# A change to a kernel

A Trainium2 kernel in raw Bass. Each change is traced through the code before it is run; then its result is given, and at the end why.

## The inputs

From the reference program:

~~~python
D_MODEL = 1024
BATCH = 1
SEQ = 1024
DEPTH = 2
DEC_BATCH = 1
DEC_SEQ = 32
PAST_LEN = 512
CHUNK = 64
N_MIXERS = 2
N_ATT = (DEPTH + N_MIXERS - 1) // N_MIXERS
N_REC = DEPTH // N_MIXERS
EPS = 1e-6
N_HEADS = 8
ATT_WIDTH = D_MODEL
HEAD_DIM = ATT_WIDTH // N_HEADS
N_KV_HEADS = 2
GROUP = N_HEADS // N_KV_HEADS
KV_WIDTH = N_KV_HEADS * HEAD_DIM
IDX_HEADS = 8
IDX_DIM = 128
MAX_SELECT = 256
QBLK = 128
ROPE_THETA = 10000.0
ATT_SCALE = HEAD_DIM ** -0.5
IDX_SCALE = (IDX_HEADS * IDX_DIM) ** -0.5
ATT_IN = 2 * ATT_WIDTH + 2 * KV_WIDTH + IDX_HEADS * IDX_DIM + IDX_DIM + IDX_HEADS
REC_HEADS = 8
REC_DK = 128
REC_DV = D_MODEL // REC_HEADS
REC_KW = REC_HEADS * REC_DK
REC_WIDTH = REC_HEADS * REC_DV
REC_IN = 2 * REC_KW + 2 * REC_WIDTH
kernel_name = 'dsa_hgrn2_streaming_step'
_drawn_inputs = setup_inputs
def setup_inputs(seed: int = 0) -> dict:
    key = jax.random.key(seed)
    ks = jax.random.split(key, 14)
    nrm = lambda kk, shape, scale: jax.random.normal(kk, shape, jnp.float32) * scale
    return {
        'x_prompt': nrm(ks[0], (BATCH, SEQ, D_MODEL), 1.0),
        'x_sample': nrm(ks[1], (DEC_BATCH, DEC_SEQ, D_MODEL), 1.0),
        'cache_k': nrm(ks[2], (N_ATT, DEC_BATCH, PAST_LEN, N_KV_HEADS, HEAD_DIM), 1.0),
        'cache_v': nrm(ks[3], (N_ATT, DEC_BATCH, PAST_LEN, N_KV_HEADS, HEAD_DIM), 1.0),
        'cache_kidx': nrm(ks[4], (N_ATT, DEC_BATCH, PAST_LEN, IDX_DIM), 1.0),
        'state_rec': nrm(ks[5], (N_REC, DEC_BATCH, REC_HEADS, REC_DK, REC_DV), 0.3),
        'norm_w': 1.0 + nrm(ks[6], (DEPTH, D_MODEL), 0.02),
        'final_norm_w': 1.0 + nrm(ks[7], (D_MODEL,), 0.02),
        'att_w_in': nrm(ks[8], (N_ATT, D_MODEL, ATT_IN), D_MODEL ** -0.5),
        'att_w_out': nrm(ks[9], (N_ATT, ATT_WIDTH, D_MODEL), ATT_WIDTH ** -0.5),
        'rec_w_in': nrm(ks[10], (N_REC, D_MODEL, REC_IN), D_MODEL ** -0.5),
        'rec_w_out': nrm(ks[11], (N_REC, REC_WIDTH, D_MODEL), REC_WIDTH ** -0.5),
        'rec_gnorm_w': 1.0 + nrm(ks[12], (N_REC, REC_HEADS, REC_DV), 0.02),
        'rec_lb_logits': nrm(ks[13], (N_REC, REC_KW), 0.5),
    }
def setup_inputs(seed=0):
    import zlib
    import numpy as np
    out = dict(_drawn_inputs(seed))
    spreads = {}
    factors = {'state_rec': 7.621, 'final_norm_w': 2.863, 'rec_gnorm_w': 5.538}
    for name, (base, spread) in spreads.items():
        noise = np.random.default_rng([zlib.crc32(name.encode()), seed]).standard_normal(out[name].shape)
        drawn = base * np.exp(spread * noise) if base else spread * noise
        out[name] = __import__('jax').numpy.asarray(drawn.astype(out[name].dtype))
    for name, factor in factors.items():
        out[name] = (out[name] * factor).astype(out[name].dtype)
    return out
~~~

## The kernel

This version passes the check below. Parts that the changes do not touch are left out, as marked.

~~~python
from contextlib import ExitStack
import numpy as np
import concourse.bass as bass
from concourse import mybir
ALU = mybir.AluOpType
ACT = mybir.ActivationFunctionType
AX = mybir.AxisListType
F32 = mybir.dt.float32
F32R = mybir.dt.float32r
BF16 = mybir.dt.bfloat16
U32 = mybir.dt.uint32
U8 = mybir.dt.uint8
P = 128
D = 1024
KT = D // P
SEQ, DEC, PAST = 1024, 32, 512
T = SEQ + DEC
NT = (T + P - 1) // P
SAMPLE = NT - 1
CW = T // 3
EPS = 1e-6
HEADS, KVH, GROUP, HD = 8, 2, 4, 128
IH = 8
# ... lines 24 to 31 left out
VW = KVH * HD + IH
# ... lines 33 to 44 left out
def span(t):
    return slice(t * P, t * P + rows(t))
# ... lines 47 to 56 left out
BIG = KT * T * 4
def build(nc, io):
    with ExitStack() as ctx:
        def sem(name):
            return ctx.enter_context(nc.semaphore(name))
        ps = [ctx.enter_context(nc.psum_tensor(f"bank{i}", [P, 512], F32)) for i in range(4)]
        wide = ctx.enter_context(nc.psum_tensor("wide", [P, 4, 512], F32))
        space = Space(nc, (nc.sbuf_base + 31) // 32 * 32)
        ident = space("ident", [P, P])
        columns = space("columns", [P, 4, KT])
# ... lines 67 to 70 left out
        S = dict(io=io, sem=sem, ps=ps, wide=wide, ident=ident, columns=columns, half=half, stats=stats,
                 lo_at=lo_at, third_at=third_at, rest_at=rest_at)
        S["hn_hi"] = Space(nc, hi_at)("hn_hi", [P, KT, T], F32R)
        S["hn_lo"] = Space(nc, lo_at)("hn_lo", [P, KT, T], F32R)
        S["gT"] = Space(nc, third_at)("qiT_zT_gT", [P, KT, T])
        S["pT"] = Space(nc, hi_at)("pT", [P, 2, 8, GROUP, P])
        S["wf_raw"] = Space(nc, hi_at)("wf_raw", [P, KT, D])
        S["wf_lo"] = Space(nc, hi_at)("wf_lo", [P, KT, D], F32R)
        S["wf_hi"] = Space(nc, lo_at)("wf_hi", [P, KT, D], F32R)
        S["rw_raw"] = Space(nc, third_at)("rw_raw", [P, REC_SLOTS, KT, P])
        S["rw_lo"] = Space(nc, third_at)("rw_lo", [P, REC_SLOTS, KT, P], F32R)
        S["rw_hi"] = Space(nc, third_at + REC_SLOTS * KT * P * 4)("rw_hi", [P, REC_SLOTS, KT, P], F32R)
        S["rec_raw_in"] = [sem(f"rec_raw_in{i}") for i in range(REC_SLOTS)]
        S["rec_hi_done"], S["rec_lo_done"] = sem("rw_hi"), sem("rw_lo")
        S["q_dram"] = nc.dram_tensor("q_rotated", (HEADS, HD, T), F32, kind="Internal").ap()
        S["h_dram"] = nc.dram_tensor("residual", (T, D), F32, kind="Internal").ap()
        S["g_dram"] = nc.dram_tensor("gated", (RH, DV, T), F32, kind="Internal").ap()
# ... lines 88 to 96 left out
        S["wv_raw"] = Space(nc, v_at)("wv_raw", [P, KT, VW])
        S["wv_lo"] = Space(nc, v_at)("wv_lo", [P, KT, VW], F32R)
        w_at = space.at
        S["w_raw"] = space("w_raw", [P, W_SLOTS, KT, P])
        S["w_lo"] = Space(nc, w_at)("w_lo", [P, W_SLOTS, KT, P], F32R)
        S["w_hi"] = space("w_hi", [P, W_SLOTS, KT, P], F32R)
# ... lines 103 to 106 left out
        S["wo_raw"] = Space(nc, w_at)("wo_raw", [P, KT, D])
        S["wo_lo"] = Space(nc, w_at)("wo_lo", [P, KT, D], F32R)
        assert w_at + KT * D * 4 <= space.at
# ... lines 110 to 117 left out
        S["wo_hi"] = [Space(nc, at)(f"wo_hi{n}", [P, KT, 512], F32R) for n, at in enumerate((space.at, rest_at))]
# ... lines 119 to 125 left out
def split_normed(dve, S, layer, bank, g, t, tr_ready, count, hi_done, lo_done, act_hi_done=None):
# ... lines 127 to 130 left out
    hi = S["hn_hi"][:, 4 * g:4 * g + 4, span(t)]
# ... lines 132 to 137 left out
    for k in range(4):
        last = dve.scalar_tensor_tensor(S["hn_lo"][:, 4 * g + k, span(t)], x[:, k], w[:, k:k + 1],
                                        hi[:, k].bitcast(F32), ALU.mult, ALU.subtract)
    last.then_inc(lo_done, 1)
def product(pe, out, left, right):
    passes = [(l, r) for k in range(KT) for l, r in ((left[0](k), right[0](k)), (left[0](k), right[1](k)),
                                                     (left[1](k), right[0](k)))]
    for n, (l, r) in enumerate(passes):
        last = pe.matmul(out, l, r, start=n == 0, stop=n == len(passes) - 1)
    return last
def out_weights_hi(act, S, c):
    (ks, cols), n = weight_pieces()[c], c // 2
    act.copy(S["wo_hi"][n][:, ks, :], S["wo_raw"][:, ks, cols]).then_inc(S["wo_hi_done"], 1)
def out_weights_lo(engine, S, c):
    (ks, cols), n = weight_pieces()[c], c // 2
    engine.wait_ge(S["wo_hi_done"], c + 1)
    engine.tensor_tensor(S["wo_lo"][:, ks, cols], S["wo_raw"][:, ks, cols], S["wo_hi"][n][:, ks, :].bitcast(F32),
                         ALU.subtract).then_inc(S["wo_lo_done"], 1)
def split_weights_hi(act, S, c):
    slot = c % W_SLOTS
    act.wait_ge(S["raw_in"][slot], 16 * (c // W_SLOTS + 1))
    act.copy(S["w_hi"][:, slot], S["w_raw"][:, slot]).then_inc(S["w_hi_done"], 1)
def split_weights_lo(pool, S, c):
    slot = c % W_SLOTS
    pool.wait_ge(S["w_hi_done"], c + 1)
    pool.tensor_tensor(S["w_lo"][:, slot], S["w_raw"][:, slot], S["w_hi"][:, slot].bitcast(F32),
                       ALU.subtract).then_inc(S["w_lo_done"], 1)
def token_block(t):
    return (slice(T - P, T), slice(P - DEC, P)) if t == SAMPLE else (span(t), slice(0, P))
def weight_pieces():
    return [(slice(4 * g, 4 * g + 4), slice(512 * n, 512 * (n + 1))) for n in range(2) for g in range(2)]
def output_product(pe, S, g_parts, w_parts, t, n, u):
    return product(pe, S["ps"][u % 4][:], [lambda k, x=x: x[:, t % 2, k, :] for x in g_parts],
                   [lambda k, x=x: x[n][:, k, :] for x in w_parts])
def norm_stats_pool(pool, stats, half, t, squares_ready, count, pool_order, rstd_ready):
    r = rows(t)
    pool.wait_ge(squares_ready, count)
    pool.tensor_scalar(stats[0:r, 1, t:t + 1], stats[0:r, 0, t:t + 1], 1.0 / D, EPS, ALU.mult,
                       ALU.add).then_inc(pool_order, 1)
    pool.wait_ge(pool_order, t + 1)
    pool.tensor_tensor(stats[0:r, 2, t:t + 1], stats[0:r, 1, t:t + 1], half[0:r, :],
                       ALU.pow).then_inc(rstd_ready, 1)
def token_rows(io, t):
    if t == SAMPLE:
        return io["x_sample"][0]
    return io["x_prompt"][0, span(t), :]
def cached_keys(score):
    return score[:, 0:PAST // P * 384].rearrange("p (b c) -> p b c", b=PAST // P)
def project_and_attend(nc, S, space):
    swapped = space("swapped", [P, 3, CW])
    relu = space("relu", [P, 2, 512])
    S["wi"] = space("wi", [P, NT, IH])
    S["kiTs"] = space("kiT_sample", [P, KEYS_S])
    S["signs"] = space("signs", [P, D], BF16)
    S["swapped"], S["relu"] = swapped, relu
    stages = [input_norm(nc, S), attention_project(nc, S), attention(nc, S)]
    with nc.Block() as block:
        @block.sync
        def _(sp):
            for stage in stages:
                stage["sync"](sp)
        @block.tensor
        def _(pe):
            for stage in stages:
                stage["tensor"](pe)
        @block.scalar
        def _(act):
            for stage in stages:
                stage["scalar"](act)
        @block.gpsimd
        def _(pool):
            for stage in stages:
                stage["gpsimd"](pool)
        @block.vector
        def _(dve):
            for stage in stages:
                stage["vector"](dve)
def input_norm(nc, S):
    io, sem, ps, wide = S["io"], S["sem"], S["ps"], S["wide"]
    stats, half, ident, columns = S["stats"], S["half"], S["ident"], S["columns"]
    ident_in, rows_in, norm_in = sem("ident_in"), sem("rows_in"), sem("norm_in")
    x_in, wv_in = [sem(f"x_in{i}") for i in range(3)], [sem(f"wv_in{i}") for i in range(2)]
    half_ready, squares_ready, mean_ready, rstd_ready = sem("half_ready"), sem("sq0"), sem("mean0"), sem("rstd0")
    columns_ready, columns_out = sem("columns_ready"), sem("columns_out")
    xn_ready, tr_ready, hi_done, lo_done = sem("xn_ready"), sem("tr_ready"), sem("hn_hi0"), sem("hn_lo0")
    wv_hi_done, wv_lo_done, v_ready, v_read = sem("wv_hi"), sem("wv_lo"), sem("v_ready"), sem("v_read")
    S["v_read"], S["hn_lo0_done"], S["columns_out"] = v_read, lo_done, columns_out
    FIRST_WEIGHT = 3
    w_in = io["att_w_in"][0].rearrange("(k p) c -> p k c", p=P)
    space = Space(nc, S["third_at"])
    by_row = space("by_row", [4 * KT, P])
    xin = space("xin", [P, 3, D])
    xn = space("xn", [P, 2, D])
    wv_raw, wv_lo, wv_hi = S["wv_raw"], S["wv_lo"], space("wv_hi", [P, KT, VW], F32R)
    junk = S["relu"][:].rearrange("p s c -> p (s c)")
# ... lines 233 to 239 stand in the diff
                sp.wait_ge(squares_ready, t - 2)
# ... lines 241 to 246 stand in the diff
                    sp.dma_start(wv_raw[:, ks, KV:VW], w_in[:, ks, WI0:WI0 + IH]).then_inc(wv_in[g], 16)
            if t == 2:
                sp.dma_start(by_row[0:2 * KT], io["norm_w"].rearrange("l (k p) -> (l k) p", p=P)).then_inc(rows_in, 16)
                sp.dma_start(by_row[2 * KT:3 * KT], io["rec_lb_logits"].rearrange("l (k p) -> (l k) p", p=P)).then_inc(rows_in, 16)
                sp.dma_start(by_row[3 * KT:4 * KT], io["rec_gnorm_w"][0]).then_inc(rows_in, 16)
            c = t - FIRST_WEIGHT
            if 0 <= c < W_SLOTS:
                sp.dma_start(S["w_raw"][:, c], w_in[:, :, TILES[c]:TILES[c] + P]).then_inc(S["raw_in"][c], 16)
        for name in ("cos", "sin", "limits"):
            sp.dma_start(S[name][:], io[name]).then_inc(S["tables_in"], 16)
        ck = cached_keys(S["score"])
        sp.dma_start(ck[:, :, 0:256], io["cache_k"][0, 0].rearrange("(b p) h d -> p b (h d)", p=P)).then_inc(S["cache_in"], 16)
        sp.dma_start(ck[:, :, 256:384], io["cache_kidx"][0, 0].rearrange("(b p) d -> p b d", p=P)).then_inc(S["cache_in"], 16)
        sp.dma_start(S["cv"][:], io["cache_v"][0, 0].rearrange("(b p) h d -> p b (h d)", p=P)).then_inc(S["cache_in"], 16)
    def transposed(t, g):
        return ps[2 * (t % 2) + g][:].rearrange("p (k q) -> p k q", k=4)[:, :, 0:rows(t)]
    def scalar(act):
        def upper(t):
# ... lines 265 to 270 stand in the diff
            act.copy(S["v"][0:rows(t), t, :], src[:, 0:KV])
            act.mul(S["wi"][0:rows(t), t, :], src[:, KV:VW], IDX_SCALE).then_inc(v_read, 1)
        for t in range(NT):
            r = rows(t)
            act.wait_ge(x_in[t % 3], 16 * (t // 3 + 1))
            if t:
# ... lines 277 to 289 stand in the diff
                split_weights_hi(act, S, t - FIRST_WEIGHT - 2)
        upper(NT - 1)
        for t in range(NT - 3, NT):
            read_v(t)
    def gpsimd(pool):
        pool.memset(half[:], -0.5).then_inc(half_ready, 1)
        pool.wait_ge(half_ready, 1)
        for t in range(NT):
            norm_stats_pool(pool, stats, half, t, squares_ready, t + 1, mean_ready, rstd_ready)
            if 0 <= t - FIRST_WEIGHT - 2 < W_SLOTS:
                split_weights_lo(pool, S, t - FIRST_WEIGHT - 2)
    def vector(dve):
        def scale(t):
            r = rows(t)
            dve.wait_ge(rstd_ready, t + 1)
            if t >= 2:
# ... lines 306 to 331 stand in the diff
                r = rows(t)
                pe.wait_ge(xn_ready, t + 1)
                for g in range(2):
                    if t >= 2:
                        pe.wait_ge(lo_done, 2 * (t - 2) + g + 1)
                    for k in range(4):
                        kk = 4 * g + k
                        last = pe.transpose(ps[2 * (t % 2) + g][:, k * P:k * P + r], xn[0:r, t % 2, kk * P:kk * P + P],
                                            ident[0:r, 0:r])
                    last.then_inc(tr_ready, 1)
# ... lines 342 to 357 stand in the diff
    zT, kT, kiT, v, ident, q_dram = S["gT"], S["kT"], S["kiT"], S["v"], S["ident"], S["q_dram"]
    kTs, cv, score, opened = S["kTs"], S["cv"], S["score"], S["open"]
    w_in = io["att_w_in"][0].rearrange("(k p) c -> p k c", p=P)
    qiT = zT
    tiles, SLOTS = TILES, W_SLOTS
    itiles = list(range(2, NT))
    at, off = {}, 0
    for t in itiles:
        at[t] = off
        off += keys(t)
    units = []
    for c, col in enumerate(tiles):
        if col == K0 + P:
            for t in itiles:
                for piece in range((keys(t) + 511) // 512):
                    units += [("score", h, piece, t) for h in range(IH)]
        if Z0 <= col < QI0:
            units += [("gate", c, part, zT[:, (col - Z0) // P]) for part in range(3)]
        elif col < K0:
            units += [("q", c, part, col // P) for part in range(3)]
        else:
            target = kiT[:] if col == KI0 else qiT[:, (col - QI0) // P] if col >= QI0 else kT[:, (col - K0) // P]
            units += [("rope", c, part, target) for part in range(3)]
    N = len(units)
    dves = [u[0] == "rope" for u in units]
    n_act = list(range(N + 1))
    n_dve = [sum(dves[:i]) for i in range(N + 1)]
    n_rope = [sum(u[0] in ("rope", "q") for u in units[:i]) for i in range(N + 1)]
    n_q = [sum(u[0] == "q" for u in units[:i]) for i in range(N + 1)]
    n_score = [sum(u[0] == "score" for u in units[:i]) for i in range(N + 1)]
    first_score = next(i for i, u in enumerate(units) if u[0] == "score")
    last_of_tile = {u[1]: i for i, u in enumerate(units) if u[0] != "score"}
    after = {}
    for c in range(SLOTS, len(tiles)):
        after.setdefault(min(last_of_tile[c - SLOTS] + 2, last_of_tile[c - 1]), []).append(c)
    BITS, PACE = 31, 5000
    rope_last = max(i for i, u in enumerate(units) if u[0] == "rope")
    counted_after, time = {}, 0
    for i, u in enumerate(units):
        if i > rope_last:
            time += 3850
            counted_after[i] = min(BITS, time // PACE)
    first_gate = min(i for i, u in enumerate(units) if u[0] == "gate")
    rows_before = {first_gate + 3 + 3 * t: t for t in range(NT)}
    def rotated(i):
        kind, c, part, target = units[i]
        return relu[:, n_q[i] % 2, 0:CW] if kind == "q" else target[:, part * CW:(part + 1) * CW]
    const_in, cache_in, raw_in = S["tables_in"], S["cache_in"], S["raw_in"]
    cache_tr, cache_out = sem("cache_tr"), sem("cache_out")
    lo_done, v_read = S["w_lo_done"], S["v_read"]
    q_stored = [sem("q_stored0"), sem("q_stored1")]
    acc_ready = sem("acc_ready")
    act_read, dve_read = sem("act_read"), sem("dve_read")
    sin_done, cos_done, rope_done, ki_s_done = sem("sin_done"), sem("cos_done"), sem("rope_done"), sem("ki_s_done")
    scored, order = sem("scored"), sem("select_order")
    proposed, act_counted = sem("proposed"), sem("act_counted")
    k_tr, k_out, stored, open_done = sem("k_tr"), sem("k_out"), [sem("stored0"), sem("stored1")], sem("open_done")
    v_stored = sem("v_stored")
    raw, w_hi, w_lo = S["w_raw"], S["w_hi"], S["w_lo"]
    w = (w_hi, w_lo)
    counts, limits, sel, bits, marks, ranks = (S[n] for n in ("counts", "limits", "sel", "bits", "marks", "ranks"))
    cos, sin = S["cos"], S["sin"]
    swapped, relu, wi, kiTs = S["swapped"], S["relu"], S["wi"], S["kiTs"]
    NI = len(itiles)
    SIGNED = (itiles.index(6), itiles.index(7))
    signs = S["signs"]
    k_rows = ranks[:, 0:768].rearrange("p (s c) -> p s c", s=2)
    ck = cached_keys(score)
    if True:
        def sync(sp):
            def load(c):
                if c >= SLOTS:
                    sp.wait_ge(acc_ready, last_of_tile[c - SLOTS] + 1)
                sp.dma_start(raw[:, c % SLOTS], w_in[:, :, tiles[c]:tiles[c] + P]).then_inc(raw_in[c % SLOTS], 16)
            def store_q(c, parts):
                for i, (kind, tile, part, head) in enumerate(units):
                    if kind == "q" and tile == c and part in parts:
                        sp.wait_ge(rope_done, n_rope[i + 1])
                        sp.dma_start(q_dram[head, :, part * CW:(part + 1) * CW],
                                     relu[:, n_q[i] % 2, 0:CW]).then_inc(q_stored[n_q[i] % 2], 16)
# ... lines 438 to 447 left out
            for c in range(SLOTS, len(tiles) + SLOTS):
# ... lines 449 to 452 left out
                if c == SLOTS:
                    sp.wait_ge(v_read, NT)
# ... lines 455 to 467 left out
        def tensor(pe):
            def transpose_cache():
                pe.wait_ge(cache_in, 48)
                pe.wait_ge(v_read, NT)
                pe.wait_ge(S["columns_out"], 1)
                for j in range(3):
                    for b in range(PAST // P):
                        last = pe.transpose(wide[:, j, b * P:b * P + P], ck[:, b, j * P:j * P + P], ident[:])
                    last.then_inc(cache_tr, 1)
            def transpose_rows(t):
# ... lines 478 to 480 left out
                for j in range(3):
                    src = kiT[:, span(t)] if j == 2 else kT[:, j, span(t)]
                    last = pe.transpose(wide[0:rows(t), t % 2, j * P:(j + 1) * P], src, ident[:])
                last.then_inc(k_tr, 1)
            pe.wait_ge(S["hn_lo0_done"], 2 * NT)
            seen = -1
            for i, (kind, c, part, target) in enumerate(units):
# ... lines 488 to 497 left out
                if kind != "score" and c > seen:
                    seen = c
                    pe.wait_ge(lo_done, seen + 1)
                if kind in ("rope", "q", "gate"):
                    last = product(pe, bank[:, 0:CW], [lambda k, x=x: x[:, c % SLOTS, k, :] for x in w],
                                   [lambda k, x=x: x[:, k, part * CW:(part + 1) * CW] for x in hn])
                else:
# ... lines 505 to 511 left out
                    last = pe.matmul(bank[0:rows(t), 0:size], qiT[:, c, span(t)],
                                     src[:, part * size:(part + 1) * size], start=True, stop=True)
                last.then_inc(acc_ready, 1)
        def scalar(act):
            def copy_cache():
                for j in range(3):
                    act.wait_ge(cache_tr, j + 1)
                    dst = kiTs[:, 0:PAST] if j == 2 else kTs[:, j, 0:PAST]
                    act.copy(dst, wide[:, j, :]).then_inc(cache_out, 1)
            def copy_rows(t):
# ... lines 522 to 524 left out
                act.copy(k_rows[0:rows(t), t % 2, :], wide[0:rows(t), t % 2, 0:384]).then_inc(k_out, 1)
            def count_signs(step):
                act.wait_ge(proposed, step + 1)
                for i in SIGNED:
                    t = itiles[i]
                    act.activation(signs[0:rows(t), 0:keys(t)], score[0:rows(t), at[t]:at[t] + keys(t)], ACT.Sign,
                                   bias=bits[0:rows(t), (step + 1) % 2, i:i + 1].bitcast(F32), scale=-1.0,
# ... lines 532 to 534 left out
            for i, (kind, c, part, target) in enumerate(units):
# ... lines 536 to 540 left out
                if kind in ("rope", "q"):
# ... lines 542 to 544 left out
                    act.copy(swapped[0:64, r % 3, :], ps[i % 4][64:128, 0:CW])
                    last = act.copy(swapped[64:128, r % 3, :], ps[i % 4][0:64, 0:CW])
                    if kind == "q":
                        if n_q[i] >= 2:
                            act.wait_ge(q_stored[n_q[i] % 2], 16 * (n_q[i] // 2))
                        last = act.copy(rotated(i), ps[i % 4][:, 0:CW])
                    last.then_inc(act_read, 1)
                elif kind == "gate":
# ... lines 553 to 608 left out
        def vector(dve):
# ... lines 610 to 689 left out
            for i, (kind, c, part, target) in enumerate(units):
# ... lines 691 to 695 left out
                elif kind == "score":
# ... lines 697 to 699 left out
                    if s == 0:
                        dve.wait_ge(v_read, NT)
# ... lines 702 to 720 left out
def attention(nc, S):
    sem, ps, wide, pT, q_dram = S["sem"], S["ps"], S["wide"], S["pT"], S["q_dram"]
    gT, kT, v, ident = S["gT"], S["kT"], S["v"], S["ident"]
# ... lines 724 to 741 left out
    logits = wide[:].rearrange("p (s b) c -> p s (b c)", s=2)
# ... lines 743 to 756 left out
    if True:
        def sync(sp):
            for t in range(NT):
                if t == 2:
                    sp.wait_ge(logits_ready, 1)
                elif t >= 4:
# ... lines 763 to 766 left out
                if t == 3:
                    sp.wait_ge(logits_ready, 2 * HEADS)
                    for ks, cols in weight_pieces():
                        sp.dma_start(S["wo_raw"][:, ks, cols], w_out[:, ks, cols]).then_inc(wo_in, 16)
# ... lines 771 to 783 left out
        def tensor(pe):
            def multiply(i):
# ... lines 786 to 794 left out
                for a in range(0, n, 512):
                    e = min(n, a + 512)
                    last = pe.matmul(logits[0:rows(t), i % 2, a:e], queries(t)[:, h, 0:rows(t)],
                                     src[:, h // GROUP, a:e], start=True, stop=True)
                last.then_inc(logits_ready, 1)
            def transpose(i):
# ... lines 801 to 803 left out
                for u, (a, n) in enumerate(banks(i), first_bank[i]):
                    if u >= 2:
                        pe.wait_ge(pT_out, u - 1)
                    for j in range(a, a + n):
                        kr = key_rows(t, j)
                        last = pe.transpose(ps[u % 2][0:kr, (j - a) * P:(j - a) * P + r],
                                            probs[0:r, i % RING, j * P:j * P + kr], ident[0:r, 0:r])
                    last.then_inc(pT_ready, 1)
            def mix(g, quarter):
# ... lines 813 to 819 left out
                for j in range((n * quarter + 3) // 4, (n * (quarter + 1) + 3) // 4):
                    kr = key_rows(t, j)
                    src = cv[:, j] if t == SAMPLE and j < PAST // P else v[0:kr, SAMPLE if t == SAMPLE else j]
                    last = pe.matmul(ps[2 + g % 2][:, 0:4 * r].rearrange("p (g q) -> p g q", g=4),
                                     src[:, kv * HD:(kv + 1) * HD], pT[0:kr, g % 2, j, :, 0:r],
                                     start=j == 0, stop=j == n - 1)
                    if j == n - 1:
                        last.then_inc(mixed, 1)
# ... lines 828 to 839 left out
        def vector(dve):
# ... lines 841 to 846 left out
            def marking(t):
# ... lines 848 to 855 left out
                return [
# ... lines 857 to 860 left out
                    lambda: link(dve.tensor_tensor(left, limits[0:r, 0, i:i + 1], counts[0:r, i:i + 1], ALU.subtract)),
                    lambda: link(dve.tensor_tensor_scan(rank, on, on, 0.0, ALU.add, ALU.max)),
                    lambda: link(dve.scalar_tensor_tensor(rank, rank, left, on, ALU.is_le, ALU.mult)),
                    lambda: link(dve.scalar_tensor_tensor(rank, rank, 1.0, above, ALU.subtract, ALU.add)),
                    lambda: link(dve.tensor_scalar(x, rank, OFF, None, ALU.mult)),
                ]
            def shift(i):
# ... lines 868 to 872 left out
                dve.tensor_tensor_reduce(out=probs[0:r, i % RING, 0:n], in0=logits[0:r, i % 2, 0:n],
                                         in1=masks[t], scale=-ATT_SCALE, scalar=3.0e38, op0=ALU.add,
# ... lines 875 to 900 left out
        def scalar(act):
            for i in range(N + LAG):
                if i < N:
# ... lines 904 to 906 left out
                    act.activation(probs[0:r, i % RING, 0:n], probs[0:r, i % RING, 0:n], ACT.Exp, scale=-1.0,
                                   bias=low[0:r, 0, i:i + 1], accum_out=low[0:r, 1, i:i + 1]).then_inc(exp_done, 1)
                if i >= LAG:
# ... lines 910 to 913 left out
                    for u, (a, m) in enumerate(banks(i - LAG), first_bank[i - LAG]):
                        kr = key_rows(t, a)
                        act.wait_ge(pT_ready, u + 1)
                        act.copy(pT[0:kr, g % 2, a:a + m, h % 4, 0:rows(t)],
# ... lines 918 to 946 left out
def attention_out(nc, S):
    io, sem, ps, wide = S["io"], S["sem"], S["ps"], S["wide"]
    stats, half, gT, ident = S["stats"], S["half"], S["gT"], S["ident"]
# ... lines 950 to 953 left out
    tr_ready, hi_done, lo_done, stored = sem("tr1"), sem("hn_hi1"), sem("hn_lo1"), [sem("h_stored0"), sem("h_stored1")]
    space = Space(nc, S["rest_at"])
    w_hi, w_lo = S["wo_hi"], [S["wo_lo"][:, :, n * 512:(n + 1) * 512] for n in range(2)]
    space.at = S["wo_at"] + KT * D * 4
    h = space("h_rows", [P, 2, D])
    assert space.at <= S["wo_hi0_at"]
    below = Space(nc, S["rest_at"] + KT * 512 * 4)
    g_hi = below("g_hi", [P, 2, KT, P], F32R)
    g_lo = below("g_lo", [P, 2, KT, P], F32R)
# ... lines 963 to 967 left out
    if True:
# ... lines 969 to 993 left out
        def turn(pe, t):
            r = rows(t)
            pe.wait_ge(hn_scaled, t + 1)
            for g in range(2):
                if t >= 1:
                    pe.wait_ge(lo_done, 2 * (t - 1) + g + 1)
                for k in range(4):
                    kk = 4 * g + k
                    last = pe.transpose(wide[:, g, k * P:k * P + r], hn[0:r, kk * P:kk * P + P], ident[0:r, 0:r])
                last.then_inc(tr_ready, 1)
        def vector(dve):
            def transposed(t):
                for g in range(2):
                    split_normed(dve, S, 1, wide[:, g, :], g, t, tr_ready, 2 * t + g + 1, hi_done, lo_done)
            def split_lo(t):
                dve.wait_ge(g_hi_done, t + 1)
                dve.tensor_tensor(g_lo[:, t % 2], gT[:, :, token_block(t)[0]], g_hi[:, t % 2].bitcast(F32),
                                  ALU.subtract).then_inc(g_lo_done, 1)
# ... lines 1012 to 1040 left out
        def scalar(act):
            def split_hi(t):
                if t >= 2:
                    act.wait_ge(out_ready, 2 * (t - 1))
                act.copy(g_hi[:, t % 2], gT[:, :, token_block(t)[0]]).then_inc(g_hi_done, 1)
# ... lines 1046 to 1048 left out
            for t in range(NT):
# ... lines 1050 to 1052 left out
                else:
# ... lines 1054 to 1056 left out
                    for n in range(2):
                        u = 2 * t + n
                        act.wait_ge(out_ready, u + 1)
                        act.copy(rows_s[:, n * 512:(n + 1) * 512], ps[u % 4][token_block(t)[1], :]).then_inc(shifted, 1)
# ... lines 1061 to 1071 left out
    S["turn_sample"], S["hn_lo1"], S["out_read"], S["sample_read"] = lambda pe: turn(pe, SAMPLE), lo_done, h_ready, shifted
# ... lines 1073 to 1077 left out
def rec_weights_hi(act, S, c):
    slot = c % REC_SLOTS
    act.wait_ge(S["rec_raw_in"][slot], 16 * (c // REC_SLOTS + 1))
    act.copy(S["rw_hi"][:, slot], S["rw_raw"][:, slot]).then_inc(S["rec_hi_done"], 1)
def rec_weights_lo(pool, S, c):
    slot = c % REC_SLOTS
    pool.wait_ge(S["rec_hi_done"], c + 1)
    pool.tensor_tensor(S["rw_lo"][:, slot], S["rw_raw"][:, slot], S["rw_hi"][:, slot].bitcast(F32),
                       ALU.subtract).then_inc(S["rec_lo_done"], 1)
def recurrence(nc, S):
    io, sem, ps, wide, hn = S["io"], S["sem"], S["ps"], S["wide"], (S["hn_hi"], S["hn_lo"])
    g_dram, ident, columns, half = S["g_dram"], S["ident"], S["columns"], S["half"]
    SLOTS = REC_SLOTS
# ... lines 1091 to 1121 left out
    def group(g):
        return (slice(SEQ, T), slice(SAMPLE, NT), DEC) if g == 2 else (
            slice(4 * g * P, 4 * (g + 1) * P), slice(4 * g, 4 * g + 4), P)
    raw_in, lo_done = S["rec_raw_in"], S["rec_lo_done"]
# ... lines 1126 to 1140 left out
    space.at += 2 * SLOTS * KT * P * 4
# ... lines 1142 to 1175 left out
    def final_weights_lo(engine, c):
        ks, cols = weight_pieces()[c]
        engine.wait_ge(wf_hi_done, c + 1)
        engine.tensor_tensor(S["wf_lo"][:, ks, cols], S["wf_raw"][:, ks, cols],
                             S["wf_hi"][:, ks, cols].bitcast(F32), ALU.subtract).then_inc(wf_lo_done, 1)
    if True:
        def sync(sp):
# ... lines 1183 to 1192 left out
            for c, (ks, cols) in enumerate(weight_pieces()):
                sp.dma_start(S["wf_raw"][:, ks, cols], w_final[:, ks, cols]).then_inc(wf_in[c], 16)
# ... lines 1195 to 1197 left out
        def tensor(pe):
            def project(i):
# ... lines 1200 to 1202 left out
                elif i >= 2:
# ... lines 1204 to 1208 left out
                if part == 0:
                    pe.wait_ge(lo_done, c + 1)
                last = product(pe, ps[i % 4][:, 0:CW], [lambda n, x=x: x[:, c % SLOTS, n, :] for x in w],
                               [lambda n, x=x: x[:, n, part * CW:(part + 1) * CW] for x in hn])
                last.then_inc(acc_ready, 1)
            def multiply(kind, head, g, level=None):
# ... lines 1215 to 1222 left out
                for j, c in enumerate(range(cs.start, cs.stop)):
                    out = wide[0:r, i % 4, j * P:(j + 1) * P]
                    at_c = slice(c * P, c * P + r)
                    if kind == "k_T":
                        if j == 0 and g == 0:
                            pe.wait_ge(k_scaled, 8 * head + 1)
                        last = pe.transpose(out, kb[:, at_c], ident[:])
                    elif kind == "v_T":
                        if j == 0 and g == 0:
                            pe.wait_ge(acc_read, head * PER_HEAD + 9)
                        last = pe.transpose(out, vT[:, at_c], ident[:])
                    elif kind == "state":
                        if j == 0:
                            pe.wait_ge(act_read, n_act[max(at["k_T", head, g, None], at["v_T", head, g, None]) + 1])
                        last = pe.matmul(wide[:, i % 4, j * P:(j + 1) * P], kbT[0:r, c, :], v[0:r, slot, c, :],
                                         start=True, stop=True)
                    elif kind == "pairs":
# ... lines 1240 to 1244 left out
                        last = pe.matmul(out[:, 0:r], left, right, start=True, stop=True)
                    elif kind == "out":
# ... lines 1247 to 1251 left out
                        last = pe.matmul(out, pairs[0:r, c, 0:r], v[0:r, slot, c, :], start=True, stop=c == 0)
                        if c:
                            state = s0[:, slot, :] if g == 2 else states[:, c - 1, :]
                            last = pe.matmul(out, qb[:, at_c], state, start=False, stop=True)
                    else:
                        if j == 0 and g == 0:
                            pe.wait_ge(out_done, 2 * (head + 1))
                        last = pe.transpose(wide[:, i % 4, j * P:j * P + r], o[0:r, c, :], ident[0:r, 0:r])
                last.then_inc(product_ready, 1)
# ... lines 1261 to 1292 left out
        def scalar(act):
# ... lines 1294 to 1300 left out
            def read_product(kind, head, g, dst):
# ... lines 1302 to 1305 left out
                src = wide[0:r, i % 4, :].rearrange("p (c x) -> p c x", x=P)[:, 0:n]
                act.copy(dst[0:r, cs, :], src).then_inc(act_read, 1)
# ... lines 1308 to 1329 left out
            def final_weights_hi(c):
                ks, cols = weight_pieces()[c]
                act.wait_ge(wf_in[c], 16)
                act.copy(S["wf_hi"][:, ks, cols], S["wf_raw"][:, ks, cols]).then_inc(wf_hi_done, 1)
# ... lines 1334 to 1372 left out
        def gpsimd(pool):
# ... lines 1374 to 1384 left out
            for head in range(RH):
# ... lines 1386 to 1416 left out
                for c in range(2):
                    cs, r = ((slice(0, SAMPLE), P), (slice(SAMPLE, NT), DEC))[c]
# ... lines 1419 to 1431 left out
        def vector(dve):
# ... lines 1433 to 1439 left out
            dve.tensor_tensor(bound[:, 0, :], x, x, ALU.subtract).then_inc(lb_done, 1)
# ... lines 1441 to 1446 left out
            link(dve.tensor_tensor(bound[:, 4, :], bound[:, 3, :], bound[:, 3, :], ALU.subtract))
# ... lines 1448 to 1450 left out
            def gate_out(head):
                if head >= STORED:
                    dve.wait_ge(acc_ready, RH * PER_HEAD)
                for g in range(3):
# ... lines 1455 to 1459 left out
                    dve.scalar_tensor_tensor(gT[:, tokens] if head < STORED else S["gT"][:, head, tokens],
                                             wide[:, i % 4, 0:(cs.stop - cs.start) * r], columns[:, 3, head:head + 1],
                                             zT[:, head % 2, tokens], ALU.mult, ALU.mult).then_inc(dve_read, 1)
            def differences(head):
# ... lines 1464 to 1470 left out
                dve.tensor_tensor(kb[:, 0:SEQ].rearrange("p (c x) -> p c x", x=P),
                                  bc[:, :, P - 1:P].to_broadcast([P, SAMPLE, P]), bc, ALU.subtract)
                dve.tensor_tensor(kb[:, SEQ:T], b[:, T - 1:T].to_broadcast([P, DEC]), b[:, SEQ:T],
                                  ALU.subtract).then_inc(diff_ready, 1)
                for level in range(LEVELS):
# ... lines 1476 to 1482 left out
                    dve.tensor_tensor(y[:, :, 0, :], middle, x[:, :, 0, :], ALU.subtract)
                    dve.tensor_tensor(y[:, :, 1, :], x[:, :, 1, :], middle, ALU.subtract).then_inc(diff_ready, 1)
                x, y = level_view(b, 1), level_view(levels[:, LEVELS], 1)
                dve.tensor_tensor(y[:, :, 0, :], x[:, :, 0, :], x[:, :, 1, :], ALU.subtract)
                dve.tensor_tensor(y[:, :, 1, :], x[:, :, 1, :], x[:, :, 0, :], ALU.subtract).then_inc(diff_ready, 1)
# ... lines 1488 to 1508 left out
            def carry(head):
# ... lines 1510 to 1514 left out
                for g in range(3):
# ... lines 1516 to 1518 left out
                    for j, c in enumerate(range(cs.start, cs.stop)):
                        part = wide[:, i % 4, j * P:(j + 1) * P]
# ... lines 1521 to 1529 left out
                        last = dve.scalar_tensor_tensor(new, old, decay_end[:, c:c + 1], part, ALU.mult, ALU.add)
                        if c == cs.stop - 1:
                            last.then_inc(dve_read, 1)
                            dve.wait_ge(dve_read, n_dve[i + 1])
                        else:
                            link(last)
            def select_pairs(head):
                for g in range(3):
# ... lines 1538 to 1540 left out
                    part = wide[0:r, i % 4, :].rearrange("p (c x) -> p c x", x=P)[:, 0:n, 0:r]
# ... lines 1542 to 1545 left out
                for level in range(LEVELS):
                    for g in pair_groups(level):
# ... lines 1548 to 1553 left out
                        part = wide[0:r, i % 4, :].rearrange("p (c x) -> p c x", x=P)[:, 0:n, 0:r]
# ... lines 1555 to 1559 left out
            sets = ((slice(0, SAMPLE), P), (slice(SAMPLE, NT), DEC))
# ... lines 1561 to 1587 left out
def final_out(nc, S):
    io, sem, ps = S["io"], S["sem"], S["ps"]
# ... lines 1590 to 1596 left out
    g_hi = space("f_hi", [P, 2, KT, P], F32R)
    g_lo = space("f_lo", [P, 2, KT, P], F32R)
# ... lines 1599 to 1603 left out
    with nc.Block() as block:
# ... lines 1605 to 1628 left out
        def _(dve):
            def split_lo(t):
                dve.wait_ge(g_hi_done, t + 1)
                dve.tensor_tensor(g_lo[:, t % 2], gT[:, :, token_block(t)[0]], g_hi[:, t % 2].bitcast(F32),
                                  ALU.subtract).then_inc(g_lo_done, 1)
# ... lines 1634 to 1657 left out
        def _(act):
            def split_hi(t):
                if t >= 2:
                    act.wait_ge(out_ready, 2 * (t - 1))
                act.copy(g_hi[:, t % 2], gT[:, :, token_block(t)[0]]).then_inc(g_hi_done, 1)
            split_hi(0)
            for t in range(NT):
# ... lines 1665 to 1667 left out
                else:
                    for n in range(2):
                        u = 2 * t + n
                        act.wait_ge(out_ready, u + 1)
                        act.copy(rows_s[:, n * 512:(n + 1) * 512], ps[u % 4][token_block(t)[1], :]).then_inc(shifted, 1)
# ... lines 1673 to 1690 left out
def shape_constants():
# ... lines 1692 to 1707 left out
    return {"twos_mask": twos, "ident": np.eye(P, dtype=np.float32), "cos": np.concatenate([cos, cos]),
            "sin": np.concatenate([-sin, sin]), "limits": limits, "level_masks": level_masks}
def kernel(**inputs):
# ... lines 1711 to 1713 left out
    arrays, io = {}, {}
    given = {name: np.ascontiguousarray(inputs[name]) for name in INPUTS}
    given.update(shape_constants())
    for name, a in given.items():
        arrays[f"in_{name}"] = a
        io[name] = nc.dram_tensor(f"in_{name}", a.shape, mybir.dt.from_np(a.dtype), kind="ExternalInput").ap()
    for name, shape in OUTPUTS:
        io[name] = nc.dram_tensor(f"out_{name}", shape, F32, kind="ExternalOutput").ap()
# ... lines 1722 to 1724 left out
~~~

## The check

Each version is built for the chip and then run in the instruction-level simulator with its race detector on. The run must end, and the outputs must be finite and agree with the reference within bounds. A version can fail by a data race, a semaphore race, a deadlock, NaN or inf, wrong values, a read of memory that it has not written, or a refusal by the build. The simulator fills memory that was never written with NaN and refuses most reads of bytes that still belong to an earlier tile.

## Change 1, to the kernel above

~~~diff
--- before.py
+++ after.py
@@ -233,7 +233,6 @@
     norm_w = S["swapped"][:].rearrange("p s c -> p (s c)")[:, 0:D]
     KV = KVH * HD
     def sync(sp):
-        sp.dma_start(ident[:], io["ident"]).then_inc(ident_in, 16)
         for t in range(NT):
             if t >= 3:
                 sp.wait_ge(xn_ready, t - 2)
@@ -241,6 +240,7 @@
             sp.dma_start(xin[0:rows(t), t % 3, :], token_rows(io, t)).then_inc(x_in[t % 3], 16)
             if t == 0:
                 sp.dma_start(norm_w, io["norm_w"][0].partition_broadcast(P)).then_inc(norm_in, 16)
+                sp.dma_start(ident[:], io["ident"]).then_inc(ident_in, 16)
                 for g in range(2):
                     ks = slice(4 * g, 4 * g + 4)
                     sp.dma_start(wv_raw[:, ks, 0:KV], w_in[:, ks, V0:V0 + KV]).then_inc(wv_in[g], 16)
@@ -265,6 +265,10 @@
             for g in range(2):
                 act.wait_ge(tr_ready, 2 * t + g + 1)
                 act.copy(S["hn_hi"][:, 4 * g:4 * g + 4, span(t)], transposed(t, g)).then_inc(hi_done, 1)
+        def value_weights(g):
+            ks = slice(4 * g, 4 * g + 4)
+            act.wait_ge(wv_in[g], 32)
+            act.copy(wv_hi[:, ks, :], wv_raw[:, ks, :]).then_inc(wv_hi_done, 1)
         def read_v(t):
             act.wait_ge(v_ready, t + 1)
             src = wide[token_block(t)[1], 2 + t % 2, :]
@@ -277,13 +281,12 @@
                 act.wait_ge(squares_ready, t)
             act.activation(junk[0:r], xin[0:r, t % 3, :], ACT.Square,
                            accum_out=stats[0:r, 0, t:t + 1]).then_inc(squares_ready, 1)
-            if t >= 1:
+            if t == 0:
+                value_weights(0)
+                upper(0)
+                value_weights(1)
+            if t >= 2:
                 upper(t - 1)
-            if t == 1:
-                for g in range(2):
-                    ks = slice(4 * g, 4 * g + 4)
-                    act.wait_ge(wv_in[g], 32)
-                    act.copy(wv_hi[:, ks, :], wv_raw[:, ks, :]).then_inc(wv_hi_done, 1)
             if t >= 3:
                 read_v(t - 3)
             if 0 <= t - FIRST_WEIGHT - 2 < W_SLOTS:
@@ -306,26 +309,40 @@
                 dve.wait_ge(tr_ready, 2 * (t - 1))
             dve.scalar_tensor_tensor(xn[0:r, t % 2, :], xin[0:r, t % 3, :], stats[0:r, 2, t:t + 1],
                                      norm_w[0:r], ALU.mult, ALU.mult).then_inc(xn_ready, 1)
-        dve.wait_ge(norm_in, 16)
-        scale(0)
-        for t in range(NT):
-            if t + 1 < NT:
-                scale(t + 1)
+        def lower(t):
             for g in range(2):
                 dve.wait_ge(hi_done, 2 * t + g + 1)
                 at = slice(4 * g, 4 * g + 4)
                 dve.tensor_tensor(S["hn_lo"][:, at, span(t)], transposed(t, g),
                                   S["hn_hi"][:, at, span(t)].bitcast(F32), ALU.subtract).then_inc(lo_done, 1)
-            if t == 0:
-                for g in range(2):
-                    ks = slice(4 * g, 4 * g + 4)
-                    dve.wait_ge(wv_hi_done, g + 1)
-                    dve.tensor_tensor(wv_lo[:, ks, :], wv_raw[:, ks, :], wv_hi[:, ks, :].bitcast(F32),
-                                      ALU.subtract).then_inc(wv_lo_done, 1)
+        def value_weights(g):
+            ks = slice(4 * g, 4 * g + 4)
+            dve.wait_ge(wv_hi_done, g + 1)
+            dve.tensor_tensor(wv_lo[:, ks, :], wv_raw[:, ks, :], wv_hi[:, ks, :].bitcast(F32),
+                              ALU.subtract).then_inc(wv_lo_done, 1)
+        dve.wait_ge(norm_in, 16)
+        scale(0)
+        value_weights(0)
+        lower(0)
+        value_weights(1)
+        scale(1)
+        for t in range(1, NT):
+            if t + 1 < NT:
+                scale(t + 1)
+            lower(t)
             if t == 4:
                 dve.wait_ge(columns_ready, 1)
                 dve.tensor_copy(columns[:].rearrange("p l k -> p (l k)"), wide[:, 0, 0:4 * KT]).then_inc(columns_out, 1)
     def tensor(pe):
+        def values(t, g):
+            pe.wait_ge(lo_done, 2 * t + g + 1)
+            pe.wait_ge(wv_lo_done, g + 1)
+            for k in range(4 * g, 4 * g + 4):
+                for x, w in ((S["hn_hi"], wv_hi), (S["hn_hi"], wv_lo), (S["hn_lo"], wv_hi)):
+                    last = pe.matmul(wide[:, 2 + t % 2, 0:VW], x[:, k, token_block(t)[0]], w[:, k, :],
+                                     start=k == 0 and x is S["hn_hi"] and w is wv_hi,
+                                     stop=k == KT - 1 and x is S["hn_lo"])
+            return last
         pe.wait_ge(ident_in, 16)
         for t in range(NT + 1):
             if t < NT:
@@ -342,16 +359,15 @@
             if t == 4:
                 pe.wait_ge(rows_in, 48)
                 pe.transpose(wide[:, 0, 0:4 * KT], by_row[:], ident[0:4 * KT, 0:4 * KT]).then_inc(columns_ready, 1)
-            if t >= 1:
-                m = t - 1
-                pe.wait_ge(lo_done, 2 * m + 2)
-                if m == 0:
-                    pe.wait_ge(wv_lo_done, 2)
-                if m >= 2:
-                    pe.wait_ge(v_read, m - 1)
-                product(pe, wide[:, 2 + m % 2, 0:VW],
-                        [lambda k, x=x: x[:, k, token_block(m)[0]] for x in (S["hn_hi"], S["hn_lo"])],
-                        [lambda k, x=x: x[:, k, :] for x in (wv_hi, wv_lo)]).then_inc(v_ready, 1)
+            if t == 0:
+                values(0, 0)
+            elif t == 1:
+                values(0, 1).then_inc(v_ready, 1)
+            else:
+                if t >= 3:
+                    pe.wait_ge(v_read, t - 2)
+                values(t - 1, 0)
+                values(t - 1, 1).then_inc(v_ready, 1)
     return dict(sync=sync, tensor=tensor, scalar=scalar, gpsimd=gpsimd, vector=vector)
 def attention_project(nc, S):
     io, sem, ps, wide, hn = S["io"], S["sem"], S["ps"], S["wide"], (S["hn_hi"], S["hn_lo"])
~~~

### Trace

**Step 1. Hunks in order.**
- Sync: the `ident` load moves from before the loop to `t == 0`, after `norm_w`. It touches `ident` and `ident_in`.
- Scalar: `value_weights(g)` becomes a function over `wv_raw`, `wv_hi`, `wv_in[g]` and `wv_hi_done`.
- Scalar loop: trip 0 runs `value_weights(0)`, `upper(0)`, `value_weights(1)`. `upper(t - 1)` now starts at t = 2, and the block at `t == 1` is gone.
- Vector: `lower` and `value_weights` become functions. The start order is scale 0, weights 0, lower 0, weights 1, scale 1, followed by a loop from t = 1.
- Tensor: `values(t, g)` replaces `product` for V, one half of K at a time. It writes `wide[:, 2 + t % 2, 0:VW]`. Tile 0's first half runs in trip 0 and its second half in trip 1.

**Step 2. `ident`.** The only reader in this stage is the tensor engine, behind `pe.wait_ge(ident_in, 16)`, which stands before its loop. One DMA adds 16, so the count is the full one. The sync queue has no wait before trip 3 (`if t >= 3`), so the load is issued. Closed.

**Step 3. Weight halves on scalar.** Two DMAs add to `wv_in[g]`: columns 0:KV and KV:VW, 16 each. `act.wait_ge(wv_in[g], 32)` therefore means both have landed. Both are issued in sync's trip 0. `wv_hi_done` rises to 1 for g = 0 and to 2 for g = 1, in queue order on one engine, and vector waits for `g + 1`. `wv_hi` is written by ks half, and the tensor engine's k range `4 * g .. 4 * g + 3` is the same half. The counts agree.

**Step 4. `wv_lo` over `wv_raw`.** Both are built at `v_at`, so vector overwrites the raw half in place. Could scalar still be reading that half? `dve.wait_ge(wv_hi_done, g + 1)` is met only when scalar's copy of half g has completed. The other half occupies other bytes. What else lies near `v_at` is in left-out lines, but the last reads of `wv_lo` still come in the tile 8 product, as before.

**Step 5. Can the start deadlock?**
- Scalar trip 0: `Square` on tile 0 needs `x_in[0]` at 16. It gives `squares_ready` 1, and gpsimd then gives `rstd_ready` 1.
- Vector: `scale(0)` gives `xn_ready` 1. It then waits for `wv_hi_done` 1, which scalar gives from DMA alone, before `upper(0)`.
- Tensor trip 0: `xn_ready` 1, then transposes into banks 0 and 1, so `tr_ready` reaches 2. It then enters `values(0, 0)`, waiting for `lo_done` 1 and `wv_lo_done` 1.
- Scalar: `upper(0)` needs `tr_ready` 1 and 2, both given before the tensor engine blocks. `hi_done` reaches 2. `value_weights(1)` needs only DMA.
- Vector: `lower(0)` gives `lo_done` 2, weights 1 gives `wv_lo_done` 2, and `scale(1)` needs `rstd_ready` 2, from scalar's trip 1 square, which follows `upper(0)` and `value_weights(1)` without any further tensor dependence.
- Tensor trip 1: `xn_ready` 2, transposes into banks 2 and 3, then `values(0, 1)` with `lo_done` 2 and `wv_lo_done` 2. `v_ready` becomes 1.

No engine waits on something later in a chain that waits on it.

**Step 6. A middle trip and the last.**
- Vector loop t = 1: `scale(2)` waits for `tr_ready` 2, and `lower(1)` waits for `hi_done` 3 and 4. Scalar gives these in trip 2 after the square of tile 2, whose load is unguarded.
- Tensor trip 2: transposes wait for `lo_done` 1 and 2. Then `values(1, 0)` and `values(1, 1)` wait for 3 and 4 and write wide bank 3, so far unused.
- Scalar trip 3: the square of tile 3 needs sync's third-trip load, guarded by `xn_ready` 1 and `squares_ready` 1, both met. Then come `upper(2)` and `read_v(0)` with `v_ready` 1.
- Tensor trip 3: `v_read` 1 is required before wide bank 2 is reused for tile 2. Scalar's `upper(2)` depends on the trip 2 transposes, not on this product, so no cycle arises.
- T = 1056 gives NT = 9. Tensor trip 9 waits for `v_read` 7, that is `read_v(6)`, which runs after scalar's loop and needs `v_ready` 7 from trip 7. In general `v_read >= t - 2` equals the old `m - 1`.

**Step 7. Does the split product accumulate correctly?** `start` is true only at k = 0 with `hn_hi` and `wv_hi`, the first matmul; `x is S["hn_hi"]` compares the same object. `stop` is true at k = 7 with `hn_lo`, the last. The three passes per k keep their order, so the sums are the same 24 terms. For tile 0, trip 1's transposes come between the halves. Could they clear the open group? The Trainium skill's PSUM page says a first matmul clears the bits of its own 2 KiB bank only. The transposes write `ps[2]` and `ps[3]`, while the group sits in `wide` bank 2, another tensor and bank. The column transpose at t = 4 precedes `values(3, 0)`, so no group is open there.

**Step 8. Are operands written when each half reads them?** `lo_done` at `2 * t + g + 1` covers half g of tile t and everything earlier. Vector waited for `hi_done` before each, so `hn_hi` is covered as well. Tile 8 reads tokens 928 to 1055, which reach into tile 7. `lo_done` 17 lies past tile 7's 15 and 16, so these columns exist. The `wv_lo_done` wait now stands in every call, and `wv_hi` follows from it through vector's own wait. The removed `2 * m + 2` wait is not missed, because k 4 to 7 wait for it in the second call.

**Step 9. Bank and buffer reuse.** Transposes of tile t overwrite a bank only after `lo_done` for tile t - 2, which follows scalar's and vector's reads. Scalar reads a V bank only after `v_ready`, incremented by the final matmul; for tile 0, the unsignalled first half precedes it on the same engine, and the PSUM page has matmuls complete in program order. `xn` slots are guarded by `tr_ready` at `2 * (t - 1)`, and `xin` slots by `xn_ready` and `squares_ready`. The `junk` buffer keeps `act.wait_ge(squares_ready, t)`. `scale(1)` coming after `lower(0)` only delays it.

**Step 10. Operand rules.** The new matmuls use the old tiles, dtypes and shapes: 128 rows, 264 columns, within one bank. No new allocation appears.

**Step 11. Weighing.** No fault was found. The riskiest new access is the tile 0 accumulation left open across trip 1's transposes; it closes on the separate banks `ps[2 * (t % 2) + g]` and `wide[:, 2 + t % 2]`, with `start` true only at k = 0. The small remainder is the left-out layout. The forecast is that the version passes.

Verdict before the run: it passes the check (chance of passing: 94 in 100).

### Result

The version passed the check. It also gave the right result on a Trainium2 chip.

## Why change 1 passed

A near version failed with a data race:

~~~text
PsumBankConflict: PSUM bank conflict (core 0): PE WRITE(wide) and the earlier Activation READ(wide) both use PSUM bank 6, partitions 0-31, and nothing orders them: the earlier instruction is Activation instruction #14 and engine PE is only synchronized with Activation instructions through #11.
Prior Instruction I-3993 : ACT Activation out=[dt.float32@wi_90_set:[[72, 128], [1, 8]]] in=[dt.float32@wide_set+1280:[[2048, 128], [1, 8]], 0, 0.03125, 0] func=ActivationFunctionType.Identity  update:S[v_read]++1
[cut]
~~~

From that version to this one:

~~~diff
--- before.py
+++ after.py
@@ -365,6 +365,6 @@
                 values(0, 1).then_inc(v_ready, 1)
             else:
-                if t >= 4:
-                    pe.wait_ge(v_read, t - 3)
+                if t >= 3:
+                    pe.wait_ge(v_read, t - 2)
                 values(t - 1, 0)
                 values(t - 1, 1).then_inc(v_ready, 1)
~~~

The change breaks most easily where a V bank is reused. `values(t - 1, 0)` writes `wide[:, 2 + (t - 1) % 2, 0:VW]`, the bank tile t - 3 used, and the scalar engine reads that bank in `read_v(t - 3)`. The `mul` into `wi` ends that read and raises `v_read` to t - 2. So the tensor engine must see `v_read` at t - 2 before trip t writes, and `if t >= 3: pe.wait_ge(v_read, t - 2)` asks exactly that; trip 3 waits for 1.

The near version asked for `v_read` at t - 3 from t = 4, one tile too few. Its trip 3 had no wait at all, and `values(2, 0)` wrote bank 2 of `wide` over tile 0. The message fits: a PE write to `wide` against the Activation read at `wide_set+1280`, the instruction that updates `v_read`, with PE synchronized only through instruction #11 and the read at #14. With four `ps` banks before it, bank 6 is likely index 2 of `wide`. The message does not name the trip, but the `mul`'s output `wi_90_set` carries no offset, so the read is tile 0's `read_v(0)`; trip 4 already waits for `v_read` 1, so only trip 3's write can be unordered with it.

The wait in `values` on `lo_done` does not cover this read, because `read_v` follows `upper` on scalar. The rule is in the Trainium skill's PSUM page: two engines on one bank and quadrant need ordering, and the hardware does not arbitrate.

The trace in hindsight. The forecast was right. Step 6 decided it: tensor trip 3 requires `v_read` 1 before bank 2 of `wide` is rewritten, trip 9 requires 7, and `v_read >= t - 2` equals the old `m - 1` with m = t - 1. Step 9 names the other direction of the same bank, reads after `v_ready`. Recounted: NT is 9 for T = 1056, VW is 2 * 128 + 8 = 264, tile 8 reads tokens 928 to 1055, and its `lo_done` values are 17 and 18. Step 4 rested partly on left-out layout near `v_at`; the pass settles that for the simulator, and the correct chip result is reported separately.

To carry over. When a product into alternating PSUM banks is split or moved between loop trips, recompute in the new loop variable the count that the reader of the same bank must have reached before the first write, and check the first trip that reuses a bank.
